# A change to a kernel

A Trainium2 kernel in raw Bass. Each change is traced through the code before it is run; then its result is given, and at the end why.

## The inputs

From the reference program:

~~~python
D_MODEL = 1024
BATCH = 1
SEQ = 256
DEPTH = 1
MIX = D_MODEL // 2
GM_CHUNK = 128
GM_GROUPS = 4
GM_GW = MIX // GM_GROUPS
CONV_WIDTH = 4
LRU_BLOCKS = 8
LRU_BW = MIX // LRU_BLOCKS
LRU_C = 8.0
N_HEADS = 8
HEAD_DIM = MIX // N_HEADS
N_KV = 2
HPG = N_HEADS // N_KV
CMP_LEN = 32
CMP_STRIDE = 16
SLC_LEN = 64
SLC_TOPN = 8
WIN = 512
Q_BLOCK = 128
NSA_Q = N_HEADS * HEAD_DIM
NSA_KV = N_KV * HEAD_DIM
POOL_WINDOWS = (2, 4, 8, 16)
POOL_GROUPS = len(POOL_WINDOWS)
POOL_GW = MIX // POOL_GROUPS
N_BRANCH = 4
N_GROUPS = 4
EXPERTS_PER_GROUP = 4
N_EXPERTS = N_GROUPS * EXPERTS_PER_GROUP
EXPERT_TOPK = 2
D_EXPERT = D_MODEL // 2
EPS = 1e-6
NEG_INF = -1e30
FORCE_SCORE = 1e6
IN_SPLITS = (MIX, MIX, MIX, MIX, NSA_Q, 6 * NSA_KV, 3 * N_HEADS, MIX, N_BRANCH * D_MODEL)
N_IN = sum(IN_SPLITS)
_gather_bg = jax.vmap(jax.vmap(_gather_blocks))
DEPTH_2 = 2
CHUNK = 64
HEAD_DIM_2 = 64
NORM_EPS = 1e-6
D_RWKV = D_MODEL // 2
N_RWKV_HEADS = D_RWKV // HEAD_DIM_2
D_CONV = D_MODEL // 2
def setup_inputs(seed=0):
    out = dict(first_inputs(seed))
    for name, value in second_inputs(seed + 1).items():
        if name != "x":
            out[name + "_2"] = value
    return out
def setup_inputs(seed=0):
    import zlib
    import numpy as np
    out = dict(_drawn_inputs(seed))
    spreads = {}
    factors = {'gm_norm_g': 8.0,
     'gm_b': 2.703,
     'lru_ba': 8.0,
     'lru_bx': 8.0,
     'cmp_pe': 8.0,
     'pool_scale': 2.914,
     'router_b_expert': 4.842,
     'a_lnx_g_2': 4.844,
     'a_lnx_b_2': 3.607,
     'b_ln_g_2': 3.477,
     'b_ln_b_2': 3.665,
     'c_q_norm_g_2': 7.591,
     'c_k_norm_g_2': 8.0,
     'router_b_group': 8.0}
    for name, (base, spread) in spreads.items():
        noise = np.random.default_rng([zlib.crc32(name.encode()), seed]).standard_normal(out[name].shape)
        drawn = base * np.exp(spread * noise) if base else spread * noise
        out[name] = jnp.asarray(drawn.astype(out[name].dtype))
    for name, factor in factors.items():
        out[name] = (out[name] * factor).astype(out[name].dtype)
    return out
~~~

## The kernel

This version passes the check below. Parts that the changes do not touch are left out, as marked.

~~~python
import numpy as np
import concourse.bass as bass
from concourse import mybir
from contextlib import ExitStack
FP32 = mybir.dt.float32
BF16 = mybir.dt.bfloat16
F32R = mybir.dt.float32r
ACT = mybir.ActivationFunctionType
ALU = mybir.AluOpType
AX = mybir.AxisListType
P = 128
D = 1024
T = 256
KD = D // P
MIX = 512
MT = MIX // P
TT = T // P
UNIT = 2048
UC = UNIT // KD
# ... lines 20 to 37 left out
ARENA = 26368
SIDES_2 = ["gu0", "gu1", "kk0", "kk1", "bo0", "bo1", "conv", "ln1", "ln2"] + ["f"] + [f"hs{n}" for n in range(8)]
SCALE = HD ** -0.5
N_GRP = 4
GRP_STEPS = N_EXP // N_GRP * D_EXP // UC
MOE_STEPS = N_GRP * GRP_STEPS
N_TILES = N_GRP + 1
SPARSE_STEPS = N_TILES * GRP_STEPS
N_SLOT = N_TILES * P
# ... lines 47 to 107 left out
BRANCH = 8
SQUARE = 4
# ... lines 110 to 147 left out
def lay_out(a):
# ... lines 149 to 162 left out
    ab = column_units(a["a_w_in_2"][0])
# ... lines 164 to 203 left out
def build(nc, x, gains, stream, small_1, cmp_w1, small_2, consts, slots, out):
    extra = 3 * (SPARSE_STEPS - MOE_STEPS)
    n_units = stream.shape[0] + extra
    with ExitStack() as ctx:
        def sb(name, shape, dt=FP32):
            return ctx.enter_context(nc.sbuf_tensor(name, shape, dt))
        sems = {}
        def S(name):
            if name not in sems:
                sems[name] = ctx.enter_context(nc.semaphore("s_" + name))
            return sems[name]
        ring = sb("ring", [P, RING, UNIT])
        con = sb("con", [P, W_C])
        with nc.sbuf_tensor("late_1", [P, DEAD_1], F32R) as late_1:
            pass
        sm1 = sb("sm1", [P, W_1])
# ... lines 220 to 229 stand in the diff
        tiny = sb("tiny", [P, 256])
        overflow = sb("overflow", [P, 1], mybir.dt.int32)
        with nc.sbuf_tensor("arena", [P, ARENA], FP32) as arena:
# ... lines 233 to 238 stand in the diff
        with nc.sbuf_tensor("hid_m", [P, 2, 2, 2, P], F32R) as hid_m, nc.sbuf_tensor("place_m", [P, N_GRP, T], F32R) as place_m:
            pass
        hid_2 = sb("hid_2", [P, 2, 2, 2, T], F32R)
        with nc.sbuf_tensor("y_2", [P, 2, D], F32R) as y_2:
            pass
        F = sb("F", [P, TT, D])
        with nc.sbuf_tensor("junk", [P, TT, 2 * D], BF16) as junk:
            pass
        with nc.sbuf_tensor("ST", [P, TT, N_SLOT], F32R) as ST, nc.sbuf_tensor("sil_m", [P, UC], FP32) as sil_m, \
                nc.sbuf_tensor("mid_m", [P, 2, UC], FP32) as mid_m:
# ... lines 249 to 252 left out
        h_hi, h_lo = h_2[:, 0, :, :], h_2[:, 1, :, :]
        bank = [ctx.enter_context(nc.psum_tensor(f"bank{n}", [P, 512], FP32)) for n in range(8)]
        sums = bank[0:4]
        def C(name):
            a, w = OFF_C[name]
            return con[:, a:a + w]
        def P1(name):
            a, w = OFF_1[name]
            return sm1[:, a:a + w]
# ... lines 262 to 264 left out
        def tiles(ap, n):
            return ap.rearrange("p (m t) -> p m t", m=n)
# ... lines 267 to 301 left out
        v1 = tiles(cut(TT * MIX), TT)
        gates3 = tiles(cut(TT * 24), TT)
        KPE = 2 * 16 + 4
        att_sp = cut(2 * 16 * KPE + 2 * T)
        att_s = tiles(att_sp[:, 0:768], 2)
        att_p = [att_sp[:, 768:1152], att_sp[:, 1152:1536], kvc_flat[:, 0:384]]
# ... lines 308 to 316 stand in the diff
        g_exp, key, one_g, in_g, o1, o2, rest, tmp_8 = (tiles(cut(8), 2) for _ in range(8))
        before = cut(12)
        picked = cut(32).rearrange("p (t g e) -> p t g e", t=2, g=4)
        w_6 = tiles(cut(12), 2)
        over_4, over_1 = cut(4), cut(1)
        def place_of(i):
            return place_m[:, i, :] if i < N_GRP else late_1[:, 4 * MIX:4 * MIX + T]
# ... lines 324 to 360 left out
        hb_a, hb_x, lam_t, lam_z, lam_l, lam_c = (small(20 + 4 * n, 4) for n in range(6))
# ... lines 362 to 368 left out
        ss_p, ss_n, rp, rn, ss_t = small(200, 4), small(204, 2), small(206, 2), small(208, 2), small(210, 2)
        rc, qg8, minus_half = small(212, 6 * N_TILES), small(104, 1), small(244, 1)
# ... lines 371 to 389 left out
        D_UNITS = {"proj": 0, "branch": PROJ_1, "w_out": PROJ_1 + BRANCH, "moe": PROJ_1 + BRANCH + SQUARE}
# ... lines 391 to 438 left out
        FOLLOW = {"moe": "ffn0", "ffn1": "ffn2"}
        def in_order(name, n):
            if n < 3 * STEPS[name]:
                return name, n
            return (FOLLOW[name], n - 3 * STEPS[name]) if name in FOLLOW else None
        TURN0, HI0, H32, n_turn, n_hi, n_32 = {}, {}, {}, 0, 0, 0
# ... lines 445 to 451 stand in the diff
        SUMS = {"moe": ("w_out", "add"), "ffn0": ("moe", "first"), "ab": ("ffn0", "half"), "ffn1": ("ab_out", "whole"),
                "ffn2": ("ffn1", "half"), "c": ("ffn2", "half"), "ffn3": ("c_out", "whole"), "end": ("ffn3", "half")}
        SIDE_BEFORE = {"moe": "po1", "ffn1": "ln2", "c": "ln2", "ffn3": "hs7"}
        BY_TILE = ("ab", "c")
        def turn_bank(name, t, half):
            return (4, 7)[half] if name in BY_TILE else 4 + 2 * t + half
        FIRST_SPLIT = {"moe": "moe", "ffn1": "ffn1", "c": "c", "ffn3": "ffn3"}
        SPLIT_EARLY = {"moe": 2, "ffn1": 2, "c": 1, "ffn3": 2}
        POSTS = [name for name in NORMS if name in SUMS and SUMS[name][1] in ("half", "whole")]
        SCALED = ("proj", "ab", "c")
        WITH_H = ("proj", "c")
        GAIN_POST = {name: len(NORMS) - 1 + n for n, name in enumerate(["ffn0"] + POSTS)}
        def sums_ready(name, t):
            of = SUMS[name][0]
            if name == "ffn0":
                return "scattered", 2 * (N_TILES - 1) + t + 1
            if t == 0:
                return "sums_0", NB[name] - (NB[name] > NB["ffn0"])
            return "unit_used", D_UNITS[of] + (3 * STEPS[of] if of in STEPS else SQUARE)
        def schedule(run_slot, run_mg):
# ... lines 472 to 474 left out
                    if j >= 3:
                        run_slot(2 * (j - 3) + half)
# ... lines 477 to 484 stand in the diff
        block = ctx.enter_context(nc.Block())
        @block.sync
        def _(sp):
            group = []
            def unit_at(u):
                m0 = D_UNITS["moe"]
# ... lines 491 to 495 left out
                if not group:
                    sp.wait_ge(S("route_dve"), AT["over_ok"])
# ... lines 498 to 505 left out
            def load_gain(row, place):
                sp.dma_start(G[:, place, :], gains[row:row + 1, :].to_broadcast([P, D])).then_inc(S(f"gain{place}"), 16)
# ... lines 508 to 513 left out
            sp.dma_start(sm1[:, :], small_1[:, :]).then_inc(S("sm1"), 16)
# ... lines 515 to 522 left out
            for u in range(RING, n_units):
                if u in gain_at:
                    name = gain_at[u]
                    if name != "end":
                        sp.wait_ge(S("hs"), 2 * NB[name])
                        load_gain(NB[name], 1)
                    if name != "moe":
                        sp.wait_ge(S("x_new"), 2 * (NB[name] - 1))
# ... lines 531 to 534 left out
            for t in range(TT):
                sp.wait_ge(S("x_new"), 2 * (NB["end"] - 1) + t + 1)
# ... lines 537 to 539 left out
        def _(pool):
# ... lines 541 to 560 left out
            def pre_power(name, t):
                pool.wait_ge(S("ss_n"), 2 * NB[name] + t + 1)
                power(rn[:, t:t + 1], ss_n[:, t:t + 1], EPS).then_inc(S("rn"), 1)
# ... lines 564 to 567 left out
            pool.wait_ge(S("x_turned"), 4)
            link(pool.memset(att_sp[:, 0:32 * KPE], 0.0))
            pool.memset(rec[:, :, 0:3], 0.0).then_inc(S("zeroed"), 1)
            pool.wait_ge(S("unit_used"), PROJ_SPLIT)
# ... lines 572 to 593 left out
            pool.wait_ge(S("x_turned"), 4 * NB["ab"] + 4)
# ... lines 595 to 601 left out
        def _(act):
# ... lines 603 to 620 left out
            def split(name, n):
                unit = D_UNITS[name] + n
                act.wait_ge(S(f"unit{unit % RING}"), 16 * (unit // RING + 1))
                if PREV[unit] is not None:
                    act.wait_ge(S("unit_used"), PREV[unit] + 1)
                act.activation(w_slot(unit)[:, 0, :], ring[:, unit % RING, :], ACT.Copy).then_inc(S("w_hi"), 1)
# ... lines 627 to 629 left out
            def post_sums(name):
                kind, of = SUMS[name][1], FIRST_SPLIT.get(name)
                for t in range(TT):
# ... lines 633 to 642 left out
                    elif kind == "first":
                        act.wait_ge(S("x_moe"), t + 1)
                        act.activation(junk[:, t, 0:D], X[:, t, :], ACT.Square, scale=1.0 / 32,
# ... lines 646 to 652 stand in the diff
                        turned_in(name, t)
                        pre_sums(name, t)
                    if of and t == 0 and SPLIT_EARLY[name] < 2:
                        split(of, 1)
            def pre_sums(name, t):
                if name == "proj":
                    act.wait_ge(S(("x", "x2")[t]), 16)
                else:
                    act.wait_ge(S("x_new"), 2 * (NB[name] - 1) + t + 1)
                act.activation(SQ[:, 4 * t:4 * t + 4, :] if name == "proj" else tiles(junk[:, t, D:2 * D], 4),
                               tiles(X[:, t, :], 4), ACT.Square, scale=1.0 / 32,
                               accum_out=ss_n[:, t:t + 1]).then_inc(S("ss_n"), 1)
            def turned_in(name, t):
                tok = slice(t * P, (t + 1) * P)
                for half in range(2):
                    ks, src = slice(4 * half, 4 * half + 4), tiles(bank[turn_bank(name, t, half)][:, :], 4)
                    act.wait_ge(S("x_turned"), 4 * NB[name] + 2 * t + half + 1)
                    if name == "ab":
                        act.activation(H[:, ks, tok], src, ACT.Copy).then_inc(S("h_32"), 1)
                    else:
                        act.activation(h_hi[:, ks, tok], src, ACT.Copy).then_inc(S("h_hi"), 1)
# ... lines 674 to 704 left out
            act.activation(v_rstd, v_ss, ACT.Sqrt, bias=C("eps")[:, 0:1], scale=1.0 / MIX).then_inc(S("v_sums"), 1)
# ... lines 706 to 718 left out
            def weights_out(n):
# ... lines 720 to 723 left out
                act.activation(att_t[:, n % 2, 0:w], bank[2 + n % 2][:, 0:w], ACT.Copy).then_inc(S("pt_free"), 1)
            def run_mg(j, half):
# ... lines 726 to 733 left out
                if j == 2:
                    act.wait_ge(S("lam_dve"), AT["lam_abs"])
                    act.activation(lam_z, lam_t, ACT.Exp, scale=-1.0).then_inc(S("lam_act"), 1)
                    act.wait_ge(S("lam_dve"), AT["lam_u"])
                    act.activation(lam_l, lam_t, ACT.Ln).then_inc(S("lam_act"), 1)
# ... lines 739 to 755 left out
                if j == 13:
                    act.wait_ge(S("lam_dve"), AT["log_a"])
                    act.activation(th_i[:, :, :], th_r[:, :, :], ACT.Tanh).then_inc(S("tanh_l"), 1)
                    act.activation(th_r[:, :, :], th_r[:, :, :], ACT.Exp).then_inc(S("decay"), 1)
                if j == 15:
                    act.wait_ge(S("lam_dve"), AT["e_ok"])
                    act.activation(e_b[:, :, :], e_b[:, :, :], ACT.Sqrt).then_inc(S("e_root"), 1)
            def run_slot(n):
                if n < N_SLOTS:
                    exp(n)
                if 2 <= n < N_SLOTS + 2:
# ... lines 767 to 773 stand in the diff
                def split_at(n):
# ... lines 775 to 803 stand in the diff
                        act.wait_ge(S("route_dve"), AT["rc_ok"])
                    act.wait_ge(S("unit_used"), m0 + place_A("moe", s) + 2)
                    act.activation(sil_m[:, :], bank[4][:, 0:UC], ACT.Silu, scale=rc[:, 6 * i + 4:6 * i + 5]).then_inc(S("m_silu"), 1)
# ... lines 807 to 809 left out
                    act.activation(hid_m[:, s % 2, :, 0, :], tiles(bank[5][:, 0:T], 2), ACT.Copy).then_inc(S("m_hi"), 1)
                    if s == 2:
                        act.wait_ge(S("route_pe"), AT["placed"])
                        act.activation(place_m[:, 0:2, :], tiles(bank[0][:, :], 2), ACT.Copy)
                        act.activation(place_m[:, 2:4, :], tiles(bank[1][:, :], 2), ACT.Copy)
                        act.activation(place_of(N_GRP), bank[2][:, 0:T], ACT.Copy).then_inc(S("route_act"), 1)
# ... lines 816 to 824 left out
            def gated(name):
# ... lines 826 to 830 left out
                def silu(s, t):
                    if s == 0:
                        act.wait_ge(S("rn"), 2 * NB[name] + t + 1)
                    if t == 0:
                        act.wait_ge(S("gu_0"), GU0[name] + s + 1)
                    else:
                        act.wait_ge(S("unit_used"), D_UNITS[name] + place_A(name, s) + 2)
                    act.activation(sil[:, t, :], bank[4 + t][:, 0:UC], ACT.Silu, scale=rn[:, t:t + 1]).then_inc(S("silu"), 1)
                def hid_in(s, ts):
                    act.wait_ge(S("hid_turned"), TURN0[name] + s + ts.start + 1)
                    tok = slice(P * ts.start, P * ts.stop)
                    act.activation(hid_2[:, s % 2, :, 0, tok], tiles(bank[6][:, :], 2)[:, :, tok], ACT.Copy).then_inc(S("hid_hi"), 1)
# ... lines 843 to 883 left out
            for n in range(2):
                act.wait_ge(S("side_full"), SI[f"gu{n}"] + 1)
                act.activation(gup[:, 2 * n:2 * n + 2, :], tiles(bank[7][:, :], 2), ACT.Copy).then_inc(S("side_free"), 1)
# ... lines 887 to 901 left out
            act.activation(bh_tok, bank[3][:, :], ACT.Copy, scale=-1.0).then_inc(S("tok_ok"), 1)
# ... lines 903 to 921 left out
            for c in range(TT):
                act.wait_ge(S("rw_full"), 3 * c + 1)
                act.activation(rw_r, bank[4 * c][:, :], ACT.Copy).then_inc(S("rw_r"), 1)
                make_diags(DIAG_RUNS[3 * c])
                act.wait_ge(S("rw_full"), 3 * c + 2)
                act.activation(rw_u, bank[4 * c + 1][:, :], ACT.Copy).then_inc(S("rw_u"), 1)
# ... lines 928 to 932 left out
            act.activation(gn_rs, gn_sum, ACT.Sqrt, bias=C("eps")[:, 1:2], scale=1.0 / HD).then_inc(S("gn_root"), 1)
# ... lines 934 to 939 left out
            act.activation(e_mean, bank[7][:, 0:T], ACT.Copy, scale=1.0 / MIX).then_inc(S("side_free"), 1)
# ... lines 941 to 955 left out
            for n in range(4):
                split_ahead("c", n, C_SPLIT)
                evac(f"c{8 + n}", f_v[:, :, n * UC:(n + 1) * UC], ACT.Copy, scale=0.5)
                if n == 2:
                    act.wait_ge(S("f_dve"), AT["f_abs"])
                    act.activation(fe[f_rows, :], fa[f_rows, :], ACT.Exp, scale=-1.0).then_inc(S("f_act"), 1)
                if n == 3:
                    act.wait_ge(S("f_dve"), AT["f_one"])
                    act.activation(fl[f_rows, :], fa[f_rows, :], ACT.Ln).then_inc(S("f_act"), 1)
            def turned_out(n):
                act.wait_ge(S("side_full"), SI[f"hs{n}"] + 1)
# ... lines 967 to 1009 left out
        def _(dve):
# ... lines 1011 to 1049 left out
            def gained(name, t):
                if t == 0:
                    dve.wait_ge(S("gain1"), 16 * (NB[name] + 1))
                if t == 0 and name == "ffn0":
                    dve.wait_ge(S("scattered"), 2 * N_TILES)
                if name in SCALED:
                    dve.wait_ge(S("rn"), 2 * NB[name] + t + 1)
                    ins = dve.scalar_tensor_tensor(F[:, t, :], X[:, t, :], rn[:, t:t + 1], G[:, 1, :], ALU.mult, ALU.mult)
                else:
                    ins = dve.tensor_tensor(F[:, t, :], X[:, t, :], G[:, 1, :], ALU.mult)
                ins.then_inc(S("hs"), 1)
            def turned_in(name, t):
                tok = slice(t * P, (t + 1) * P)
                for half in range(2):
# ... lines 1064 to 1066 left out
                    dve.wait_ge(S("h_hi"), HI0[name] + 2 * t + half + 1)
                    dve.tensor_tensor(h_lo[:, ks, tok], src, h_hi[:, ks, tok].bitcast(FP32), ALU.subtract).then_inc(S("h_lo"), 1)
# ... lines 1069 to 1079 left out
            dve.wait_ge(S("sm1"), 16)
# ... lines 1081 to 1085 left out
            dve.tensor_tensor(lam_t, lam_d, P1("lam"), ALU.max).then_inc(S("lam_dve"), 1)
# ... lines 1087 to 1178 left out
            def lam_1():
                dve.wait_ge(S("lam_act"), AT["lam_z"])
                dve.tensor_scalar(lam_t, lam_z, 1.0, None, ALU.add).then_inc(S("lam_dve"), 1)
            def lam_2():
                dve.wait_ge(S("lam_act"), AT["lam_l"])
# ... lines 1184 to 1241 left out
            for n in range(4):
                if n == 3:
                    link(dve.tensor_scalar(SQ[:, :, :], SQ[:, :, :], 0.5, None, ALU.mult))
                for half in range(2):
                    unit = 2 * n + half
                    dve.wait_ge(S("unit_used"), D_UNITS["branch"] + unit + 1)
                    for b in range(2):
# ... lines 1249 to 1254 left out
                            dve.wait_ge(S("br_free"), 2 * unit + b + 1)
                            dve.scalar_tensor_tensor(SQ[:, d0:d0 + 2, :], H[:, d0:d0 + 2, :], 0.5, SQ[:, d0:d0 + 2, :],
                                                     ALU.mult, ALU.add).then_inc(S("merged"), 1)
# ... lines 1258 to 1278 stand in the diff
            def const_4(name):
                return C(name).unsqueeze(1).to_broadcast([P, 2, N_GRP])
            def first_top(dst, src, top):
# ... lines 1282 to 1284 left out
                return dve.tensor_tensor(dst, key, bc(k_max, 4), ALU.is_equal)
            def sparse():
                m0, places = D_UNITS["moe"], 3 * SPARSE_STEPS
# ... lines 1288 to 1301 stand in the diff
                        dve.wait_ge(S("y_hi"), 2 * i + half + 1)
                        dve.tensor_tensor(y_2[:, 1, d], bank[6 + half][:, :], y_2[:, 0, d].bitcast(FP32), ALU.subtract)\
                           .then_inc(S("y_lo"), 1)
                def add_back(i, t):
                    dve.wait_ge(S("scattered"), 2 * i + t + 1)
# ... lines 1307 to 1319 stand in the diff
                link(dve.tensor_reduce(g_max, gl, AX.X, ALU.max))
                first_top(one_g, gl, g_max).then_inc(S("route_dve"), 1)
                dve.tensor_tensor(g_exp, gl, bc(g_max, 4), ALU.subtract).then_inc(S("route_dve"), 1)
                dve.wait_ge(S("route_dve"), AT["one_g"])
                link(dve.tensor_tensor(tmp_8, one_g, const_4("grp_at"), ALU.mult))
                link(dve.tensor_reduce(g_ofs, tmp_8, AX.X, ALU.add))
                for t in range(TT):
                    ins = dve.tensor_tensor(picked[:, t, :, :], lg[:, t, 4:20].rearrange("p (g e) -> p g e", g=4),
                                            one_g[:, t, :].unsqueeze(2).to_broadcast([P, 4, 4]), ALU.mult)
# ... lines 1329 to 1332 left out
                dve.wait_ge(S("route_pe"), AT["ranked"])
                dve.tensor_copy(before, bank[5][:, 0:12]).then_inc(S("route_dve"), 1)
                dve.wait_ge(S("route_dve"), AT["rank_read"])
# ... lines 1336 to 1347 left out
                dve.tensor_tensor(w2, m2, m1, ALU.subtract).then_inc(S("route_dve"), 1)
# ... lines 1349 to 1351 left out
                dve.wait_ge(S("route_act"), AT["rt_e"] + 1)
                link(dve.tensor_reduce(g_sum, g_exp, AX.X, ALU.add))
                link(dve.tensor_scalar(w1, w2, 1.0, None, ALU.add))
                link(dve.tensor_tensor(w1, w1, g_sum, ALU.mult))
                link(dve.reciprocal(w1, w1))
                link(dve.tensor_tensor(w1, w1, rn, ALU.mult))
                link(dve.tensor_tensor(w2, w2, w1, ALU.mult))
                link(dve.tensor_tensor(o1, o1, bc(w1, 4), ALU.mult))
                link(dve.tensor_tensor(o2, o2, bc(w2, 4), ALU.mult))
                dve.tensor_tensor(w_6[:, :, 0:4], o1, o2, ALU.add)
                dve.tensor_copy(w_6[:, :, 4:6], bc(rn, 2)).then_inc(S("route_dve"), 1)
                link(dve.tensor_scalar(over_4, before[:, 8:12], float(P), None, ALU.is_gt))
# ... lines 1364 to 1373 stand in the diff
                    dve.wait_ge(S("m_silu"), s + 1)
                    e = 6 * i + j // 2
                    dve.scalar_tensor_tensor(mid_m[:, s % 2, :], bank[4][:, UC:2 * UC], rc[:, e:e + 1], sil_m[:, :], ALU.mult, ALU.mult)\
# ... lines 1377 to 1380 left out
                    dve.tensor_tensor(hid_m[:, s % 2, :, 1, :], tiles(bank[5][:, 0:T], 2), hid_m[:, s % 2, :, 0, :].bitcast(FP32),
                                      ALU.subtract).then_inc(S("m_lo"), 1)
# ... lines 1383 to 1393 left out
            def gated(name):
# ... lines 1395 to 1403 left out
                def hid_left(s, ts):
# ... lines 1405 to 1407 left out
                    dve.tensor_tensor(hid_2[:, s % 2, :, 1, tok], tiles(bank[6][:, :], 2)[:, :, tok],
                                      hid_2[:, s % 2, :, 0, tok].bitcast(FP32), ALU.subtract).then_inc(S("hid_done"), 1)
# ... lines 1410 to 1434 left out
            def shift(n):
                dve.wait_ge(S("proj_free"), GI[f"ab{n}"] + 1)
# ... lines 1437 to 1455 left out
            dve.tensor_tensor(e_p[:, :, :], cum_l[:, :, :], lw[:, :, :], ALU.subtract).then_inc(S("logs"), 1)
# ... lines 1457 to 1518 left out
            for c in range(TT):
                for p in range(4):
                    for par in range(2):
                        job = 8 * c + 2 * p + par
                        dve.wait_ge(S("gram_full"), job + 1)
                        dve.tensor_tensor(gram[:, 8 * c + 4 * par + p, :, :], tiles(bank[par + 2 * (p % 2)][:, :], 4),
                                          tiles(C("gram"), 4), ALU.mult).then_inc(S("gram_free"), 1)
# ... lines 1526 to 1603 left out
            def scaled_out(n):
# ... lines 1605 to 1607 left out
                if n >= 2:
                    dve.wait_ge(S("side_full"), SI[f"hs{n - 2}"] + 1)
# ... lines 1610 to 1620 left out
            def forget_2():
                dve.wait_ge(S("f_act"), AT["f_exp"])
                dve.tensor_scalar(fa[s, :], fe[s, :], 1.0, None, ALU.add).then_inc(S("f_dve"), 1)
            def forget_3():
                dve.wait_ge(S("f_dve"), AT["f_one"])
# ... lines 1626 to 1629 left out
                dve.wait_ge(S("f_act"), AT["f_log"])
# ... lines 1631 to 1648 left out
            def fox_slot(n):
                if n < N_FOX:
# ... lines 1651 to 1654 left out
                    dve.tensor_tensor(fat_s[:, b, :], bank[b][:, 0:384], C("mask3"), ALU.add).then_inc(S("fsc_free"), 1)
# ... lines 1656 to 1684 left out
        def _(pe):
# ... lines 1686 to 1699 left out
            def x_turn(name, t):
                pe.wait_ge(S("hs"), 2 * NB[name] + t + 1)
                for half in range(2):
# ... lines 1703 to 1708 left out
                    ins.then_inc(S("x_turned"), 1)
# ... lines 1710 to 1714 left out
            def split_channels(ps, name, n):
# ... lines 1716 to 1718 left out
                ins.then_inc(S("unit_used"), 1)
            def split_tokens(ps, name, n, ts=range(TT)):
# ... lines 1721 to 1726 left out
                if t == TT - 1:
                    ins.then_inc(S("unit_used"), 1)
# ... lines 1729 to 1743 left out
            def unit_channels(ps, w, halves=(0, 1)):
                for c in halves:
                    ins = project(ps[:, c * T:(c + 1) * T], lambda k: w[:, k, c * P:(c + 1) * P])
                if c == 1:
                    ins.then_inc(S("unit_used"), 1)
            def half_unit(name, half):
                n = FULL[name][1] - 1
                if half == 0:
                    unit_channels(group_begin(name), unit_ready(n), (0,))
                else:
# ... lines 1754 to 1760 stand in the diff
            keep_busy(16)
            pe.wait_ge(S("h_lo"), 4)
            for name in ("u0", "u1", "v0", "v1", "ga0", "ga1", "re0", "re1", "q0", "q1", "kvc"):
                (split_tokens if name[0] == "v" else split_channels)(group_begin(name), "proj", FULL[name][1] - 1)
            pe.wait_ge(S("con"), 16)
            for c, kind in enumerate("sw"):
                n = FULL[f"v{kind}"][1] - 1
                ps, w = group_begin(f"k{kind}"), split_ready("proj", n)
                halves(ps[:, 0:T], lambda a, k: w[a][:, k, 0:P], h_hi, h_lo, KD).then_inc(S("part_full"), 1)
                ps, w = group_begin(f"v{kind}"), unit_ready(n)
                pe.wait_ge(S("h_32"), 4)
                project_tokens(ps, lambda k: w[:, k, P:2 * P], P).then_inc(S("unit_used"), 1)
# ... lines 1773 to 1779 left out
            pe.wait_ge(S("sm1"), 16)
# ... lines 1781 to 1898 left out
            for n, y in ((0, u), (1, gate), (2, yc), (3, yd)):
                pe.wait_ge(S(ready[n][0]), ready[n][1])
                for half in range(2):
# ... lines 1902 to 1911 left out
                    ins.then_inc(S("unit_used"), 1)
            def square(name, src, then):
# ... lines 1914 to 1920 left out
                for n in range(SQUARE):
                    ins = part(0, n)
                ins.then_inc(S("sums_0"), 1)
                for n in range(SQUARE):
                    part(1, n).then_inc(S("unit_used"), 1)
                    if n == 1:
# ... lines 1927 to 1949 stand in the diff
                pe.matmul(bank[5][:, 0:4], earlier, one_g[:, 0, :], start=True, stop=True)
                pe.matmul(bank[5][:, 4:8], earlier, one_g[:, 1, :], start=True, stop=False)
                pe.matmul(bank[5][:, 4:8], ones, one_g[:, 0, :], start=False, stop=True)
                pe.matmul(bank[5][:, 8:12], ones, one_g[:, 0, :], start=True, stop=False)
                pe.matmul(bank[5][:, 8:12], ones, one_g[:, 1, :], start=False, stop=True).then_inc(S("route_pe"), 1)
                def gather(i, n):
                    at = 2 * P * (i // 2) if i < N_GRP else N_SLOT - 2 * P
                    for k in range(2):
                        d = slice((2 * n + k) * P, (2 * n + k + 1) * P)
                        for t in range(TT):
                            if i == 0 and n == 0 and k == 0:
                                pe.wait_ge(S("slots_ok"), t + 1)
                                pe.wait_ge(S("f_lo"), t + 1)
# ... lines 1963 to 1966 left out
                def gate_up(s, half):
# ... lines 1968 to 1976 left out
                    ins.then_inc(S("unit_used"), 1)
                def down(s):
# ... lines 1979 to 1989 left out
                    ins.then_inc(S("unit_used"), 1)
                def turn(s):
# ... lines 1992 to 1994 left out
                    for f in range(2):
                        ins = pe.transpose(bank[5][:, f * P:(f + 1) * P], mid_m[:, s % 2, f * P:(f + 1) * P], C("ident"))
                    ins.then_inc(S("m_turned"), 1)
                def scatter(i):
                    pe.wait_ge(S("y_lo"), 2 * i + 2)
                    if i == 0:
# ... lines 2001 to 2007 stand in the diff
                                ins = pe.matmul(sums[2 * t + half][:, :], place_of(i)[:, t * P:(t + 1) * P],
                                                y_2[:, a, 512 * half:512 * half + 512], start=(a == 0), stop=(a == 1))
                        ins.then_inc(S("scattered"), 1)
                keep_busy(6)
                for n in range(4):
                    gather(0, n)
                pe.wait_ge(S("gat_lo"), 4)
                for s in range(SPARSE_STEPS):
# ... lines 2016 to 2023 stand in the diff
                        for n in range(N_TILES):
                            for t in range(TT):
                                ins = pe.matmul(bank[7][:, 6 * n:6 * n + 6], ST[:, t, n * P:(n + 1) * P].bitcast(FP32), w_6[:, t, :],
                                                start=(t == 0), stop=(t == TT - 1))
                        ins.then_inc(S("route_pe"), 1)
                    gate_up(s, 1)
                    if s == 1:
                        pe.wait_ge(S("route_dve"), AT["rc_ok"])
                    if j == 1 and i:
                        pe.wait_ge(S("y_lo"), 2 * i)
                    if s:
# ... lines 2035 to 2040 stand in the diff
                                                   ST[:, t, n * P:(n + 1) * P].bitcast(FP32), C("ident"))
                        ins.then_inc(S("route_pe"), 1)
# ... lines 2043 to 2049 left out
                scatter(N_TILES - 1)
                x_turn("ffn0", 0)
            def gated(name, then):
                u0, g0, last = D_UNITS[name], GU0[name], STEPS[name] - 1
                turns = [TURN0[name]]
                def gate_up(s, t):
# ... lines 2056 to 2058 left out
                    for j in range(2):
# ... lines 2060 to 2062 left out
                        if s == 0:
                            pe.wait_ge(S("h_lo"), HI0[name] + 2 * t + j + 1)
                        for k in range(4):
                            x_hi, x_lo = (x[:, 4 * j + k, t * P:(t + 1) * P] for x in (h_hi, h_lo))
                            first, end = j == 0 and k == 0, j == 1 and k == 3
# ... lines 2068 to 2070 left out
                        if t == 1:
                            ins.then_inc(S("unit_used"), 1)
# ... lines 2073 to 2102 left out
                for s in range(1, last + 1):
# ... lines 2104 to 2106 left out
                    if s < last:
                        down_ready(s - 1, range(0, 2))
                        down_tile(s - 1, 0)
                        down_tile(s - 1, 1).then_inc(S("unit_used"), 1)
# ... lines 2111 to 2116 left out
                down_tile(last - 1, 1).then_inc(S("unit_used"), 1)
                down_ready(last, range(1, 2))
                down_tile(last, 1).then_inc(S("unit_used"), 1)
# ... lines 2120 to 2133 left out
            pe.wait_ge(S("h_32"), H32["ab"] + 2)
# ... lines 2135 to 2138 left out
            pe.wait_ge(S("h_32"), H32["ab"] + 4)
            for n in (6, 0):
                ab_unit_tile(n, 1).then_inc(S("unit_used"), 1)
# ... lines 2142 to 2161 left out
            def head_sums(name, src, ready, count):
                ps = side_begin(name)
                pe.wait_ge(S(ready), count)
                pe.matmul(ps[:, :], C("head1"), src, start=True, stop=True).then_inc(S("side_full"), 1)
# ... lines 2166 to 2342 left out
            def gate_quarter(j):
# ... lines 2344 to 2346 left out
                for n in range(12 * late, 12 * late + 12):
                    wp, x = ((0, h_hi), (1, h_hi), (0, h_lo))[n // KD]
# ... lines 2349 to 2412 left out
~~~

## The check

Each version is built for the chip and then run in the instruction-level simulator with its race detector on. The run must end, and the outputs must be finite and agree with the reference within bounds. A version can fail by a data race, a semaphore race, a deadlock, NaN or inf, wrong values, a read of memory that it has not written, or a refusal by the build. The simulator fills memory that was never written with NaN and refuses most reads of bytes that still belong to an earlier tile.

## Change 1, to the kernel above

~~~diff
--- before.py
+++ after.py
@@ -220,10 +220,10 @@
         sm2 = sb("sm2", [P, W_2])
         X = sb("X", [P, TT, D])
         G = sb("G", [P, 2, D])
-        with nc.sbuf_tensor("f_lo", [P, TT, D], F32R) as f_lo:
+        with nc.sbuf_tensor("f_hi", [P, TT, D], F32R) as f_hi:
             pass
         H = sb("H", [P, KD, T])
-        with nc.sbuf_tensor("f_hi", [P, TT, D], F32R) as f_hi:
+        with nc.sbuf_tensor("f_lo", [P, TT, D], F32R) as f_lo:
             pass
         SQ = sb("SQ", [P, KD, T])
         rstd = sb("rstd", [P, T])
@@ -233,6 +233,8 @@
             pass
         w_a = sb("w_a", [P, SPLIT, 2, UNIT], F32R)
         with nc.sbuf_tensor("xg", [P, 2, 2, KD, P], F32R) as xg:
+            pass
+        with nc.sbuf_tensor("h_route", [P, KD, T], FP32) as h_route:
             pass
         h_2 = sb("h_2", [P, 2, KD, T], F32R)
         w_b = sb("w_b", [P, SLOTS - SPLIT, 2, UNIT], F32R)
@@ -308,9 +310,7 @@
         keys_2 = tiles(att_sp[:, 32 * KPE:32 * KPE + 2 * T], 2)
         kpe = att_sp[:, 0:32 * KPE].rearrange("p (c l n) -> p c l n", c=2, l=16)
         v_junk = SQ[:, 4:8, :].rearrange("p k t -> p (k t)")
-        w_r2 = late_1[:, 0:2 * KD * 20].rearrange("p (a k n) -> p a k n", a=2, k=KD)
         slot_no = sm1[:, MIX:MIX + N_SLOT]
-        lg_t = sm1[:, 3 * MIX:3 * MIX + T]
         cut = Carve(sm1, 4 * MIX, 3 * MIX + T)
         lg = tiles(cut(40), 2)
         g_max, k_max, rank, slot, g_ofs, m1, m2, w1, w2, g_sum = (cut(2) for _ in range(10))
@@ -445,7 +445,7 @@
         for name in ("proj", "moe", "ffn0", "ab", "ffn1", "ffn2", "c", "ffn3"):
             TURN0[name], HI0[name], H32[name] = n_turn, n_hi, n_32
             n_turn += STEPS.get(name, -1) + 1 if name != "moe" else 0
-            n_hi += 0 if name == "ab" else 4
+            n_hi += 0 if name in ("ab", "moe") else 4
             n_32 += 4 if name in ("proj", "ab", "c") else 0
         NORMS = ["proj", "moe", "ffn0", "ab", "ffn1", "ffn2", "c", "ffn3", "end"]
         NB = {name: n for n, name in enumerate(NORMS)}
@@ -477,8 +477,8 @@
             for n in range(26, N_SLOTS + 3):
                 run_slot(n)
         AT = {}
-        for steps in (("one_g", "rt_1", "rank_read", "rt_2", "w_6", "over_ok", "rc_ok"), ("lg_full", "lg_turned", "ranked", "rc_full", "placed"),
-                      ("lg_t", "rt_e", "rt_e", "place_ok"), ("lam_abs", "lam_u", "log_a", "e_ok"), ("lam_z", "lam_l"),
+        for steps in (("one_g", "rt_1", "rank_read", "rt_2", "w_6", "over_ok", "rc_ok"), ("lg_0", "lg_1", "ranked", "rc_full", "placed"),
+                      ("rt_e", "rt_e", "place_ok"), ("lam_abs", "lam_u", "log_a", "e_ok"), ("lam_z", "lam_l"),
                       ("f_abs", "f_one"), ("f_exp", "f_log")):
             for n, step in enumerate(steps):
                 AT.setdefault(step, n + 1)
@@ -646,7 +646,14 @@
                                        accum_out=ss_p[:, 2 * t:2 * t + 1]).then_inc(S("ss_f"), 1)
                     if name == "end":
                         continue
-                    if name in SCALED:
+                    if name == "moe":
+                        pre_sums(name, t)
+                        act.wait_ge(S("hs"), 2 * NB["moe"] + t + 1)
+                        act.activation(f_hi[:, t, :], F[:, t, :], ACT.Copy).then_inc(S("f_hi"), 1)
+                        act.wait_ge(S("x_turned"), 4 * NB["moe"] + 2 * t + 1)
+                        act.activation(h_route[:, 0:4, t * P:(t + 1) * P], tiles(bank[turn_bank("moe", t, 0)][:, :], 4), ACT.Copy)\
+                           .then_inc(S("x_route"), 1)
+                    elif name in SCALED:
                         pre_sums(name, t)
                         turned_in(name, t)
                     else:
@@ -767,7 +774,6 @@
                     weights_out(n - 2)
             schedule(run_slot, run_mg)
             act.wait_ge(S("merged"), 4)
-            act.activation(w_r2[:, 0, :, :], P1("w_route").rearrange("p (k n) -> p k n", k=KD), ACT.Copy).then_inc(S("wr_hi"), 1)
             post_sums("moe")
             def sparse():
                 m0, places = D_UNITS["moe"], 3 * SPARSE_STEPS
@@ -775,29 +781,23 @@
                     split(*(("moe", n) if n < places else ("ffn0", n - places)))
                 def gather_hi(i, n):
                     act.wait_ge(S("gathered"), 4 * max(i - 1, 0) + n + 1)
-                    src = bank[n][:, :].rearrange("p (k b c) -> p k b c", k=2, b=2)
-                    bufs = range(2) if i == 0 else (i % 2,)
-                    for b in bufs:
-                        half = b if i == 0 else int(i > 2)
-                        ins = act.activation(xg[:, b, 0, 2 * n:2 * n + 2, :], src[:, :, half, :], ACT.Copy)
-                    ins.then_inc(S("gat_hi"), 1)
+                    src = bank[n][:, :].rearrange("p (k b c) -> p k b c", k=2, b=2)[:, :, int(i in (1, 3, 4)), :]
+                    act.activation(xg[:, i % 2, 0, 2 * n:2 * n + 2, :], src, ACT.Copy).then_inc(S("gat_hi"), 1)
                 def y_high(i):
                     act.wait_ge(S("unit_used"), m0 + place_D("moe", GRP_STEPS * (i + 1) - 1) + 1)
                     for half in range(2):
                         act.activation(y_2[:, 0, 512 * half:512 * half + 512], bank[6 + half][:, :], ACT.Copy).then_inc(S("y_hi"), 1)
-                act.wait_ge(S("unit_used"), D_UNITS["w_out"] + SQUARE)
-                for t in range(TT):
-                    act.activation(f_hi[:, t, :], F[:, t, :], ACT.Copy).then_inc(S("f_hi"), 1)
-                act.wait_ge(S("route_pe"), AT["lg_full"])
-                act.activation(lg_t[0:20, :], bank[7][0:20, 0:T], ACT.Copy).then_inc(S("route_act"), 1)
                 split_at(2)
                 act.wait_ge(S("route_dve"), AT["rt_1"])
                 act.activation(g_exp, g_exp, ACT.Exp).then_inc(S("route_act"), 1)
                 act.wait_ge(S("route_dve"), AT["rt_2"])
                 act.activation(w2, w2, ACT.Exp).then_inc(S("route_act"), 1)
+                act.activation(sil_m[:, 0:1], w2[:, 0:1], ACT.Silu)
                 for n in range(4):
                     gather_hi(0, n)
                 split_at(3)
+                for n in range(4):
+                    gather_hi(1, n)
                 for s in range(SPARSE_STEPS):
                     i, j = s // GRP_STEPS, s % GRP_STEPS
                     if s == 0:
@@ -1258,21 +1258,34 @@
                         elif n:
                             dve.wait_ge(S("br_free"), 2 * unit + b + 1)
                             link(dve.tensor_tensor(SQ[:, d0:d0 + 2, :], SQ[:, d0:d0 + 2, :], H[:, d0:d0 + 2, :], ALU.add))
+            def route_in(t):
+                if t == 1:
+                    low_tokens(0)
+                dve.wait_ge(S("x_turned"), 4 * NB["moe"] + 2 * t + 2)
+                dve.tensor_copy(h_route[:, 4:8, t * P:(t + 1) * P], tiles(bank[turn_bank("moe", t, 1)][:, :], 4))\
+                   .then_inc(S("x_route_2"), 1)
+                if t == 1:
+                    low_tokens(1)
+            def low_tokens(t):
+                if t == 0:
+                    dve.wait_ge(S("unit_used"), D_UNITS["w_out"] + SQUARE)
+                dve.wait_ge(S("f_hi"), t + 1)
+                dve.tensor_tensor(f_lo[:, t, :], F[:, t, :], f_hi[:, t, :].bitcast(FP32), ALU.subtract).then_inc(S("f_lo"), 1)
             def norms(name):
                 of = FIRST_SPLIT.get(name)
                 for t in range(TT):
                     if of and t < SPLIT_EARLY[name]:
                         split(of, t)
                     sums_in(name, t)
-                    if name != "end":
+                    if name == "moe":
+                        gained(name, t)
+                        route_in(t)
+                    elif name != "end":
                         gained(name, t)
                         turned_in(name, t)
                     if of and t == 0 and SPLIT_EARLY[name] < 2:
                         split(of, 1)
             dve.wait_ge(S("merged"), 4)
-            dve.wait_ge(S("wr_hi"), 1)
-            dve.tensor_tensor(w_r2[:, 1, :, :], P1("w_route").rearrange("p (k n) -> p k n", k=KD),
-                              w_r2[:, 0, :, :].bitcast(FP32), ALU.subtract).then_inc(S("wr_lo"), 1)
             norms("moe")
             def bc(x, n):
                 return x.unsqueeze(2).to_broadcast([P, 2, n])
@@ -1288,14 +1301,10 @@
                 def split_at(n):
                     split(*(("moe", n) if n < places else ("ffn0", n - places)))
                 def gather_lo(i, n):
-                    dve.wait_ge(S("gat_hi"), 4 * max(i - 1, 0) + n + 1)
-                    src = bank[n][:, :].rearrange("p (k b c) -> p k b c", k=2, b=2)
-                    bufs = range(2) if i == 0 else (i % 2,)
-                    for b in bufs:
-                        half = b if i == 0 else int(i > 2)
-                        ins = dve.tensor_tensor(xg[:, b, 1, 2 * n:2 * n + 2, :], src[:, :, half, :],
-                                                xg[:, b, 0, 2 * n:2 * n + 2, :].bitcast(FP32), ALU.subtract)
-                    ins.then_inc(S("gat_lo"), 1)
+                    dve.wait_ge(S("gat_hi"), 4 * i + n + 1)
+                    src = bank[n][:, :].rearrange("p (k b c) -> p k b c", k=2, b=2)[:, :, int(i in (1, 3, 4)), :]
+                    dve.tensor_tensor(xg[:, i % 2, 1, 2 * n:2 * n + 2, :], src, xg[:, i % 2, 0, 2 * n:2 * n + 2, :].bitcast(FP32),
+                                      ALU.subtract).then_inc(S("gat_lo"), 1)
                 def y_low(i):
                     for half in range(2):
                         d = slice(512 * half, 512 * half + 512)
@@ -1307,13 +1316,10 @@
                     for half in range(2):
                         d = slice(512 * half, 512 * half + 512)
                         dve.tensor_tensor(X[:, t, d], sums[2 * t + half][:, :], X[:, t, d], ALU.add).then_inc(S("x_part"), 1)
-                for t in range(TT):
-                    dve.wait_ge(S("f_hi"), t + 1)
-                    dve.tensor_tensor(f_lo[:, t, :], F[:, t, :], f_hi[:, t, :].bitcast(FP32), ALU.subtract).then_inc(S("f_lo"), 1)
-                dve.wait_ge(S("route_pe"), AT["lg_turned"])
                 dve.wait_ge(S("rn"), 2 * NB["moe"] + 2)
                 for t in range(TT):
-                    ins = dve.scalar_tensor_tensor(lg[:, t, :], bank[6][:, 20 * t:20 * t + 20], rn[:, t:t + 1], P1("b_route"),
+                    dve.wait_ge(S("route_pe"), AT[f"lg_{t}"])
+                    ins = dve.scalar_tensor_tensor(lg[:, t, :], bank[2 * t][:, 0:20], rn[:, t:t + 1], P1("b_route"),
                                                    ALU.mult, ALU.add)
                 link(ins)
                 gl = lg[:, :, 0:4]
@@ -1364,10 +1370,12 @@
                 link(dve.tensor_tensor(over_4, over_4, C("grp_no"), ALU.mult))
                 link(dve.tensor_reduce(over_1, over_4, AX.X, ALU.add))
                 dve.tensor_copy(overflow[:, :], over_1).then_inc(S("route_dve"), 1)
+                for n in range(4):
+                    gather_lo(1, n)
+                dve.wait_ge(S("route_pe"), AT["rc_full"])
+                dve.tensor_copy(rc, bank[7][:, 0:6 * N_TILES]).then_inc(S("route_dve"), 1)
                 split_at(2)
                 split_at(3)
-                dve.wait_ge(S("route_pe"), AT["rc_full"])
-                dve.tensor_copy(rc, bank[7][:, 0:6 * N_TILES]).then_inc(S("route_dve"), 1)
                 dve.wait_ge(S("route_dve"), AT["rc_ok"])
                 for s in range(SPARSE_STEPS):
                     i, j = s // GRP_STEPS, s % GRP_STEPS
@@ -1754,7 +1762,7 @@
                     unit_channels(bank[5 + GI[name] % 2], ring[:, n % RING, :].rearrange("p (k n) -> p k n", k=KD), (1,))
             def keep_busy(count):
                 for _ in range(count):
-                    pe.matmul(bank[0][:, 0:P], C("ident"), C("ident"), start=True, stop=True)
+                    pe.matmul(bank[1][:, 0:P], C("ident"), C("ident"), start=True, stop=True)
             pe.wait_ge(S("con_id"), 16)
             for t in range(TT):
                 x_turn("proj", t)
@@ -1927,23 +1935,21 @@
                         x_turn(then, 0)
             pe.wait_ge(S("merged"), 4)
             square("w_out", SQ, "moe")
-            keep_busy(6)
+            route_w = P1("w_route").rearrange("p (k n) -> p k n", k=KD)
+            def logits(t):
+                pe.wait_ge(S("x_route"), t + 1)
+                pe.wait_ge(S("x_route_2"), t + 1)
+                for k in range(KD):
+                    ins = pe.matmul(bank[2 * t][:, 0:20], h_route[:, k, t * P:(t + 1) * P], route_w[:, k, :],
+                                    start=(k == 0), stop=(k == KD - 1))
+                ins.then_inc(S("route_pe"), 1)
+            logits(0)
+            keep_busy(2)
             x_turn("moe", 1)
+            keep_busy(2)
+            logits(1)
             def sparse():
                 m0 = D_UNITS["moe"]
-                keep_busy(3)
-                pe.wait_ge(S("h_lo"), HI0["moe"] + 4)
-                pe.wait_ge(S("wr_lo"), 1)
-                for a, (wp, x) in enumerate(((0, h_hi), (1, h_hi), (0, h_lo))):
-                    for k in range(KD):
-                        ins = pe.matmul(bank[7][0:20, 0:T], w_r2[:, wp, k, :], x[:, k, :], start=(a == 0 and k == 0),
-                                        stop=(a == 2 and k == KD - 1))
-                ins.then_inc(S("route_pe"), 1)
-                keep_busy(3)
-                pe.wait_ge(S("route_act"), AT["lg_t"])
-                for t in range(TT):
-                    ins = pe.transpose(bank[6][:, 20 * t:20 * t + 20], lg_t[0:20, t * P:(t + 1) * P], C("ident")[0:20, 0:20])
-                ins.then_inc(S("route_pe"), 1)
                 keep_busy(8)
                 pe.wait_ge(S("route_dve"), AT["one_g"])
                 earlier, ones = C("gram")[:, 0:P], C("ones")
@@ -2001,7 +2007,7 @@
                         pe.wait_ge(S("route_act"), AT["place_ok"])
                     if i:
                         pe.wait_ge(S("x_part"), 4 * i)
-                        pe.wait_ge(S("gat_lo"), 4 * min(i + 1, N_TILES - 1))
+                        pe.wait_ge(S("gat_lo"), 4 * min(i + 2, N_TILES))
                     for t in range(TT):
                         for half in range(2):
                             for a in range(2):
@@ -2016,8 +2022,8 @@
                     i, j = s // GRP_STEPS, s % GRP_STEPS
                     if s:
                         pe.wait_ge(S("m_ok"), s)
-                    if j == 0 and i >= 2:
-                        pe.wait_ge(S("gat_lo"), 4 * i)
+                    if j == 0 and i:
+                        pe.wait_ge(S("gat_lo"), 4 * (i + 1))
                     gate_up(s, 0)
                     if s == 0:
                         pe.wait_ge(S("route_dve"), AT["w_6"])
@@ -2035,6 +2041,7 @@
                         down(s - 1)
                     turn(s)
                     if s == 1:
+                        pe.wait_ge(S("gat_lo"), 8)
                         for n in range(N_TILES):
                             for t in range(TT):
                                 ins = pe.transpose(bank[n // 2][:, (n % 2) * T + t * P:(n % 2) * T + (t + 1) * P],
~~~

### Trace

1. Hunks in order.
   - f_hi and f_lo swap places: f_hi now sits over H, f_lo over SQ.
   - h_route [P, KD, T] is added at the address of h_2 and xg.
   - w_r2 and lg_t are removed.
   - HI0 drops "moe".
   - AT: route_pe now has lg_0 and lg_1; route_act loses lg_t.
   - ACT post_sums("moe"): pre_sums, f_hi, and a copy of bank 4 or 6 into h_route.
   - ACT, before and in sparse: the w_r2, f_hi and lg_t work goes, gather_hi takes one half per tile, and a one-column Silu from w2 to sil_m is new.
   - DVE: route_in, low_tokens, gather_lo per tile, lg from banks 0 and 2, rc before the splits.
   - PE: keep_busy moves to bank 1, logits(0) and logits(1) are new, gat_lo waits are renumbered, and a wait for 8 is added at s == 1.

2. Swapped aliases. H is KD*T = 2048 words and f_hi is TT*D = 2048 words, so each pair matches at 8 KiB. Does f_hi overwrite H while H is read? ACT runs `act.wait_ge(S("merged"), 4)` before post_sums, and the last DVE reads of H are the instructions that end in "merged". Does f_lo overwrite SQ while w_out reads it? low_tokens(0) waits `D_UNITS["w_out"] + SQUARE`. Both hold.

3. h_route. It takes the first 2048 words of the 4096 of xg, that is all of xg[:, 0]. Its first overwriter is gather_hi(0, n) on ACT, after the wait for "rt_1". DVE reaches rt_1 only after `AT["lg_0"]` and `AT["lg_1"]`, which the last matmuls of logits increment. Matmuls complete in program order by the Trainium skill's TensorE page, so the reads are over. Writers before the PE read: ACT fills k 0..3 (x_route), DVE fills k 4..7 (x_route_2), and logits(t) waits t+1 on both.

4. PSUM of the logits. Turn banks for "moe" are 4+2t+half: 4, 5, then 6, 7. ACT reads the even one and DVE the odd one. logits(0) writes bank 0, whose w_out sums DVE reads in sums_in(0) before gained raises hs; x_turn waits for hs and x_route follows. logits(1) writes bank 2 after the same chain for t = 1. keep_busy in bank 1 follows sums_in(0) by that chain, and it no longer meets DVE reading banks 0 and 2. gather(0) refills banks 0..3 after PE waited "one_g", which follows the lg reads.

5. Does the new order deadlock? PE finishes all parts of square before logits(0), so unit_used for w_out does not depend on low_tokens. x_turn("moe", 1) needs hs for t = 1, which gained gives before route_in(1). No cycle.

6. Gather counts. gather_hi(1, n) waits gathered at n+1, the same bank fill as tile 0, half 1. For i = 2, 3, 4 the starts are 256, 256 and 384, so tiles 2, 3 and 4 are halves 0, 1 and 1, matching `int(i in (1, 3, 4))`. gat_hi and gat_lo now reach 20 in all, four per tile. `4 * (i + 1)` for i = 1 is 8 and for i = 4 is 20; scatter's `4 * min(i + 2, N_TILES)` for i = 1 is 12. The transposes into banks 0..2 at s == 1 come after `gat_lo` 8, so tile 1 has been read.

7. DVE waits for gat_hi 8 before it copies rc. ACT reaches that after split_at(3); the sp wait printed for over_ok is satisfied before gather_lo(1) on DVE. PE needs only unit 0 before the rc matmuls, and units 0 and 1 are split in norms. The PREV values are left out; the printed lines show no cycle.

8. Counters. HI0["ffn0"] becomes 4, since "moe" no longer raises h_hi or h_lo. AT["rt_e"] stays at the first entry, 1, and place_ok is 3: the ACT increments are exp g, exp w2, placed. Consistent.

9. P1("w_route") is now read by PE until logits(1). Its place in sm1 and the slot load are in left-out lines, so no overlap can be shown. The operands are both FP32 and the output is 20 columns in one bank.

10. The new Silu and its neighbours:
   `act.activation(w2, w2, ACT.Exp).then_inc(S("route_act"), 1)`
   `act.activation(sil_m[:, 0:1], w2[:, 0:1], ACT.Silu)`
   The Silu has no increment of its own. Its destination sil_m is later rewritten by ACT itself, behind its wait for "rc_ok", which DVE raises after it has waited for gat_hi 8, so that side is harmless. Who else touches w2? DVE runs `dve.wait_ge(S("route_act"), AT["rt_e"] + 1)`, that is 2, which the Exp reaches on completion. Then come g_sum, w1 and its steps, and `dve.tensor_tensor(w2, w2, w1, ALU.mult)`, which writes both columns of w2.

11. Does anything make that DVE write follow the Silu's read? The links between are DVE on itself, and rn is an operand without any further ACT wait. The next ACT increment after the Silu is gat_hi, and no wait for it stands between the route_act wait and the w2 write. Value 2 of route_act certifies the Exp only. The read by ACT and the write by DVE share w2[:, 0:1] with nothing ordering them.

12. The same Silu also reads w2 straight after the Exp that writes it, with no wait. The Trainium skill's VectorE page measures stale reads for same-engine read-after-write without a semaphore, including a ScalarE accumulator output used as the next op's scale. ACT is FIFO in issue, but that does not give completion. This is a second unordered pair on the same bytes.

13. Weighing. The banks, aliases, counts and order of the rewritten routing all close on printed waits. The unclosed place is the Silu's operand: its value is thrown away, so outputs would stay right, but the read of w2 against DVE's write (and ACT's own write before it) has no edge on any schedule. The forecast is a report from the race detector. The doubt left is whether the detector credits ACT's queue order and the Silu's early timing.

Verdict before the run: it fails with a data race (chance of passing: 27 in 100).

### Result

The version failed with a data race.

~~~text
RaceCondition: Single-core race (core 0)
READ(sm1) without proper synchronization with prior op WRITE(sm1) which is Activation instruction #162, but this READ is only synchronized with Activation instructions through #159.
Prior Instruction I-1464 : ACT Activation wait:S[s_route_dve]>=4 out=[dt.float32@sm1_set+1848:[[3164, 128], [1, 2]]] in=[dt.float32@sm1_set+1848:[[3164, 128], [1, 2]], 0, 1, 0] func=ActivationFunctionType.Exp  update:S[s_route_act]++1
Current Instruction I-1465 : ACT Activation out=[dt.float32@sil_m_set:[[256, 128], [1, 1]]] in=[dt.float32@sm1_set+1848:[[3164, 128], [1, 1]], 0, 1, 0] func=ActivationFunctionType.Silu 
~~~

## Trying a fix

Step 12 found it: I-1465, the Silu, reads w2 in sm1, written by I-1464, the Exp numbered Activation #162, while synchronized only through #159. Step 11's DVE overwrite is the companion hazard. A settled operand cures both; waiting for the Exp leaves the second.

~~~diff
--- before.py
+++ after.py
@@ -793,5 +793,5 @@
                 act.wait_ge(S("route_dve"), AT["rt_2"])
                 act.activation(w2, w2, ACT.Exp).then_inc(S("route_act"), 1)
-                act.activation(sil_m[:, 0:1], w2[:, 0:1], ACT.Silu)
+                act.activation(sil_m[:, 0:1], C("eps")[:, 0:1], ACT.Silu)
                 for n in range(4):
                     gather_hi(0, n)
~~~

The Silu stays behind the Exp but reads a constant column that ACT already used as the bias for v_rstd, so neither the Exp nor the later DVE multiply touches its input. No count or space changes. The discarded result is finite. The early write to sil_m remains, ordered before the next Silu through gat_hi, gat_lo and unit_used. Hidden risks are earlier users of those bytes and the left-out slot load beside w_route. Chance of passing: 76 in 100.

The patched version failed with a data race.

~~~text
PsumBankConflict: PSUM bank conflict (core 0): Activation READ(bank0) and the earlier DVE READ(bank0) both use PSUM bank 0, partitions 0-31, and nothing orders them: the earlier instruction is DVE instruction #364 and engine Activation is only synchronized with DVE instructions through #359. Two engines may not access one 2048-byte PSUM bank within the same 32-partition quadrant at the same time, reads included and whether or not their bytes overlap (here partitions 0-127 on DVE and 0-127 on Activation): the bank is one single-ported RAM per partition and the hardware does not arbitrate. On trn2 the NEFF runs to completion and NRT reports TRAINIUM_NC_ERROR_TYPE_PSUM_COLLISION (NRT_EXEC_COMPLETED_WITH_ERR, code 1004), a colliding read can return corrupted data and a colliding Activation or DVE write is mostly dropped; measured for every pairing of a PE write, an Activation read or write and a DVE read or write in one block, clean across quadrants and across banks. Order the two with a semaphore wait, or put them on different banks. (neuron-cc's scheduler fences such pairs, in a pass c
~~~

### A second try, on top of the first

The Silu's race is gone; the run now reaches a second fault that it hid. Activation reads bank0, unordered with the earlier DVE read #364, being synchronized with DVE only through #359. Tile 1 reuses tile 0's bank fill: the change's `gather_hi(1, n)` waits only for `gathered` at n+1, already reached for `gather_hi(0, n)`. Meanwhile `gather_lo(0, n)`, released by `gat_hi` at n+1, reads bank n on DVE. Its call is left out, so #364 is likely `gather_lo(0, 0)`. The earlier `lg` read is covered by rt_1. All four banks share the slip. ACT must wait for `gat_lo` at n+1 before each tile-1 read; the other direction already waits for `gat_hi`. The message is cut after the bank rule.

~~~diff
--- before.py
+++ after.py
@@ -798,4 +798,5 @@
                 split_at(3)
                 for n in range(4):
+                    act.wait_ge(S("gat_lo"), n + 1)
                     gather_hi(1, n)
                 for s in range(SPARSE_STEPS):
~~~

Each tile-1 ACT read now follows the DVE read of the same bank, for n from 0 to 3, and gather_lo(1, n) still follows gather_hi(1, n). Later gat_lo increments come from DVE after the counted ones, so the wait is safe. Tile 0's low parts need only gat_hi from before this wait, so no cycle shows. The risk left is another hidden conflict in the left-out gather and slot lines. Chance of passing: 77 in 100.

The patched version passed the check.

The runs confirm both faults in turn; the patched version passed, but was not run on a chip. The patch cures them. It puts each tile-1 copy by ACT after DVE's tile-0 read of the same bank, and accesses to different banks may still overlap. The `gat_lo` hunk was not tested alone. That #364 is `gather_lo(0, 0)` was a guess at left-out lines. "Step 11's DVE overwrite is the companion hazard" is false: `gather_lo(0, n)` orders DVE's write after the Silu, so "leaves the second" is false too.

## Why change 1 failed

The first rule comes from the message: a read must be synchronized with the prior write, even on the same engine; queue order is not credited for such a read. Before the change no Silu that reads `w2` stood after the Exp.

The second rule comes from the second message and from the Trainium skill's PSUM page: two engines' accesses to one bank and quadrant must be ordered, reads included. Before the change `gather_hi(0, n)` copied both halves of bank n through `bufs = range(2) if i == 0`, and `gather_lo(0, n)` waited for it, so ACT did not come back to the bank for tile 1.

On a chip the read could be stale (not run), but the value is dead: by the printed lines ACT rewrites all of `sil_m` with `act.activation(sil_m[:, :], bank[4][:, 0:UC], ACT.Silu` before DVE uses it. A read also cannot alter `w2`, so the outputs would not suffer and only the checker objects.

The trace in hindsight. Step 11 is false in its conclusion, and step 13 repeats it. Step 12 reached the reported pair, though step 13 ranked step 11's DVE write first. Value 2 of `route_act` does certify the Exp only, but DVE must already have waited for something later. PE waits for `gat_lo` 4 before its first step, so DVE has to run `gather_lo(0, n)` before its own step loop. ACT raises `gat_hi` only after it has seen `rt_2`, so those calls must follow DVE's increment for `rt_2`, and the only unprinted lines there are 1349 to 1351, ahead of the `route_act` wait. The calls wait for `gat_hi` up to 4, which ACT raises after the Silu in its strict FIFO queue, so the write of `w2` follows the Silu's read. Neither message names that pair.

The first result settles step 13's doubt: the detector does not credit ACT's queue order for a read after a write. Steps 4, 7 and 9 rested partly on left-out lines (`sums_in`, PREV and the slot load). Step 6 counted the gathers but did not ask whether ACT's `gather_hi(1, n)` and DVE's `gather_lo(0, n)` can read bank n together. The second run reported a conflict that fits this pair on bank 0, so step 13 was wrong in saying that the banks all close on printed waits.

To carry over. When a dummy activation is added, check whether its input was written earlier on the same engine: without a wait or an explicit drain that covers that write this is a reported race, even if the result is never used. When one PSUM fill is read in two passes by two engines, order the reads that share a bank and a quadrant, as well as the fill.
